# A change to a kernel

A Trainium2 kernel in raw Bass. Each change is traced through the code before it is run; then its result is given, and at the end why.

## The inputs

From the reference program:

~~~python
D_MODEL = 1024
BATCH = 1
SEQ = 1024
DEPTH = 1
SSM_GROUP = 16
SSM_STATE = 64
SSM_WIDTH = D_MODEL // 2
SSM_GROUPS = SSM_WIDTH // SSM_GROUP
HEAD_DIM = 64
ATTN_PATTERNS = ((128, 1), (512, 4), (2048, 16))
N_PATTERNS = len(ATTN_PATTERNS)
HEADS_PER_PATTERN = (D_MODEL // 2) // HEAD_DIM
N_ATTN_HEADS = N_PATTERNS * HEADS_PER_PATTERN
ATTN_WIDTH = N_ATTN_HEADS * HEAD_DIM
ATTN_OUT = HEADS_PER_PATTERN * HEAD_DIM
BLOCK = 128
N_IN = SSM_WIDTH + 3 * ATTN_WIDTH + 2 * D_MODEL
D_FF = 2816
CONV_WIDTH = 3
EPS = 1e-6
kernel_name = "hybrid_s5_dilated_attn_convffn"
_drawn_inputs = setup_inputs
def setup_inputs(seed: int = 0) -> dict:
    key = jax.random.key(seed)
    ks = jax.random.split(key, 24)
    f32 = jnp.float32
    def nrm(k, shape, scale):
        return jax.random.normal(k, shape, f32) * scale
    gp = (DEPTH, SSM_GROUPS, SSM_STATE)
    return {
        'x': nrm(ks[0], (BATCH, SEQ, D_MODEL), 1.0),
        'norm_mix_g': 1.0 + nrm(ks[1], (DEPTH, D_MODEL), 0.02),
        'w_in': nrm(ks[2], (DEPTH, D_MODEL, N_IN), D_MODEL ** -0.5),
        'ssm_lambda_re': -0.5 * jnp.exp(nrm(ks[3], gp, 0.05)),
        'ssm_lambda_im': jnp.broadcast_to(jnp.pi * jnp.arange(SSM_STATE, dtype=f32), gp) + nrm(ks[4], gp, 0.01),
        'ssm_log_dt': jax.random.uniform(ks[5], (DEPTH, SSM_GROUPS), f32, math.log(1e-3), math.log(1e-1)),
        'ssm_b_re': nrm(ks[6], (DEPTH, SSM_GROUPS, SSM_STATE, SSM_GROUP), (2 * SSM_GROUP) ** -0.5),
        'ssm_b_im': nrm(ks[7], (DEPTH, SSM_GROUPS, SSM_STATE, SSM_GROUP), (2 * SSM_GROUP) ** -0.5),
        'ssm_c_re': nrm(ks[8], (DEPTH, SSM_GROUPS, SSM_GROUP, SSM_STATE), SSM_STATE ** -0.5),
        'ssm_c_im': nrm(ks[9], (DEPTH, SSM_GROUPS, SSM_GROUP, SSM_STATE), SSM_STATE ** -0.5),
        'ssm_d': nrm(ks[10], (DEPTH, SSM_WIDTH), 1.0),
        'glu_w_val': nrm(ks[11], (DEPTH, SSM_WIDTH, D_MODEL), SSM_WIDTH ** -0.5),
        'glu_w_gate': nrm(ks[12], (DEPTH, SSM_WIDTH, D_MODEL), SSM_WIDTH ** -0.5),
        'q_norm_g': 1.0 + nrm(ks[13], (DEPTH, HEAD_DIM), 0.02),
        'k_norm_g': 1.0 + nrm(ks[14], (DEPTH, HEAD_DIM), 0.02),
        'w_attn_up': nrm(ks[15], (DEPTH, ATTN_OUT, D_MODEL), ATTN_OUT ** -0.5),
        'w_out': nrm(ks[16], (DEPTH, D_MODEL, D_MODEL), D_MODEL ** -0.5),
        'norm_ffn_g': 1.0 + nrm(ks[17], (DEPTH, D_MODEL), 0.02),
        'ffn_w_gate': nrm(ks[18], (DEPTH, D_MODEL, D_FF), D_MODEL ** -0.5),
        'ffn_w_up': nrm(ks[19], (DEPTH, D_MODEL, D_FF), D_MODEL ** -0.5),
        'ffn_conv_w': nrm(ks[20], (DEPTH, CONV_WIDTH, D_FF), CONV_WIDTH ** -0.5),
        'ffn_conv_b': nrm(ks[21], (DEPTH, D_FF), 0.01),
        'ffn_w_down': nrm(ks[22], (DEPTH, D_FF, D_MODEL), D_FF ** -0.5),
    }
def setup_inputs(seed=0):
    import zlib
    import numpy as np
    out = dict(_drawn_inputs(seed))
    spreads = {}
    factors = {'norm_mix_g': 6.747,
     'ssm_lambda_re': 8.0,
     'ssm_lambda_im': 2.804,
     'ssm_log_dt': 2.904,
     'ssm_b_re': 3.929,
     'ssm_b_im': 3.977,
     'ssm_c_re': 3.93,
     'ssm_c_im': 4.009,
     'q_norm_g': 8.0,
     'k_norm_g': 8.0,
     'norm_ffn_g': 3.701,
     'ffn_conv_b': 8.0}
    for name, (base, spread) in spreads.items():
        noise = np.random.default_rng([zlib.crc32(name.encode()), seed]).standard_normal(out[name].shape)
        drawn = base * np.exp(spread * noise) if base else spread * noise
        out[name] = __import__('jax').numpy.asarray(drawn.astype(out[name].dtype))
    for name, factor in factors.items():
        out[name] = (out[name] * factor).astype(out[name].dtype)
    return out
~~~

## The kernel

This version passes the check below. Parts that the changes do not touch are left out, as marked.

~~~python
from contextlib import ExitStack
import numpy as np
import concourse.bass as bass
from concourse import mybir
F32 = mybir.dt.float32
F32R = mybir.dt.float32r
ALU = mybir.AluOpType
ACT = mybir.ActivationFunctionType
P = 128
T = 1024
D = 1024
KC = D // P
HT = 512
DH = 64
HEADS = 8
HP = HEADS // 2
DIL = (1, 4, 16)
NPAT = len(DIL)
# ... lines 19 to 25 left out
CH = 8
NCH = T // CH
GB = 8
# ... lines 29 to 44 left out
B_ALOOP, B_AEND, B_U3 = 3, 33, 39
B_E1, B_E2, B_F, B_G, B_D, B_END = 40, 56, 72, 80, 84, 106
# ... lines 47 to 50 left out
        self.eng, self.sem, self.base, self.n = eng, sem, 0, 0
    def link(self, ins):
        self.n += 1
        ins.then_inc(self.sem, 1)
        self.eng.wait_ge(self.sem, self.base + self.n)
# ... lines 56 to 61 left out
def bass_hybrid_block(nc, xT, wblocks, wup, masks, consts, gmix, gffn, gqk, lam, bmat, cmat, dsk, cw, smallc, out):
    ctx = ExitStack()
    with ctx:
        def sem(name):
            return ctx.enter_context(nc.semaphore(name))
        def tensors(stack):
            return lambda name, shape, dt=F32: stack.enter_context(nc.sbuf_tensor(name, shape, dt))
        u_scr = nc.dram_tensor("u_scr", [SSM_W, T], F32).ap()
        y_scr = nc.dram_tensor("y_scr", [SSM_W, T], F32).ap()
        o_scr = nc.dram_tensor("o_scr", [HP, P, T], F32).ap()
# ... lines 72 to 77 stand in the diff
        ident, blk_ones, ones = cst_s[:, 0], cst_s[:, 1], cst_s[:, 2]
        small = sb("small", [P, 3])
        sgn, gns, epsc = small[:, 0:1], small[:, 1:2], small[:, 2:3]
# ... lines 81 to 91 left out
        sb = tensors(ctx)
# ... lines 93 to 99 left out
        sb = tensors(ctx)
# ... lines 101 to 112 left out
        sb = tensors(ctx)
# ... lines 114 to 116 left out
        sb = tensors(h_stack)
        hhi = sb("hhi", [P, KC, T], F32R)
        hlo = sb("hlo", [P, KC, T], F32R)
        with ExitStack() as s:
# ... lines 121 to 128 left out
            run_n = sb("run_n", [P, T])
            run_z = sb("run_z", [P, T])
            num = sb("num", [P, T])
            ab_h0 = sb("ab_h0", [P, 2, HT])
            t_num = sb("t_num", [P, 2, HT])
            t_z = sb("t_z", [P, HT])
# ... lines 135 to 137 left out
        with ExitStack() as s:
            sb = tensors(s)
            sb("over_a", [P, 9 * T + T + 2 * T + 4 * T + 4 * HT + HT])
            mask = [sb(f"mask{g}", [P, 2, 256]) for g in range(NPAT)]
# ... lines 142 to 152 stand in the diff
                pr = sb("pr", [P, 12, NGROUP])
                er = sb("er", [P, 9, NGROUP])
# ... lines 155 to 158 left out
            ab = (ab_h0, ab_h1)
# ... lines 160 to 224 left out
        with ExitStack() as s:
# ... lines 226 to 230 left out
            osb = sb("osb", [P, KC // 2, T])
            fhi = sb("fhi", [P, 2, T], F32R)
# ... lines 233 to 239 stand in the diff
        hi_done, lo_done = sem("hi_done"), sem("lo_done")
        groups = sem("groups")
        gm_in, gq_in, gqk_done, xadd_done, gpre = (sem(x) for x in ("gm_in", "gq_in", "gqk_done", "xadd_done", "gpre"))
        const_in, cst_in, small_in, lam_in, x_in = sem("const_in"), sem("cst_in"), sem("small_in"), sem("lam_in"), [sem(f"x_in{i}") for i in range(KC)]
        dve_c, act_c, pool_c, waits = sem("dve_c"), sem("act_c"), sem("pool_c"), sem("waits")
        xsq_done, rs_done, ssx_done = sem("xsq_done"), sem("rs_done"), sem("ssx_done")
        prep_a, prep_b = sem("prep_a"), sem("prep_b")
        rot_done, rt_out = sem("rot_done"), sem("rt_out")
        rq_done, rden_done = sem("rq_done"), sem("rden_done")
        pev, sq_done, ss_done, rn_done, nrm_done = (sem(x) for x in ("pev", "sq_done", "ss_done", "rn_done", "nrm_done"))
# ... lines 250 to 255 stand in the diff
        o_ready, pool_dma, u_out = sem("o_ready"), sem("pool_dma"), sem("u_out")
        o_in, osplit = [sem(f"o_in{i}") for i in range(HP - 1)], sem("osplit")
# ... lines 258 to 267 left out
        t2_done, kt_ev, ln_done = sem("t2_done"), sem("kt_ev"), sem("ln_done")
# ... lines 269 to 297 left out
        def half(ap, h):
            return ap[:, h * HT:(h + 1) * HT]
# ... lines 300 to 303 left out
        def natural(ap, g, h):
            dil = DIL[g]
            v = ap.rearrange("p (i r) -> p r i", r=dil)
            return half(ap, h).rearrange("p (r i) -> p r i", r=1) if dil == 1 else v[:, h * dil // 2:(h + 1) * dil // 2, :]
        def split2(ap, g):
            dil = DIL[g]
            return ap.rearrange("p (r i) -> p r i", r=1 if dil == 1 else dil // 2)
# ... lines 311 to 326 left out
        def _(sp_):
            def load(n, src, par, cols=1024, first=False):
                if not first:
                    sp_.wait_ge(lo_done, n - 1)
                sp_.dma_start(raw[par][:, 0:cols], src).then_inc(loaded[par], 16)
# ... lines 332 to 345 left out
            def load_bc(it):
                sp_.dma_start(b_in[:], bmat.rearrange("p a (b g) c -> b p a g c", g=GB)[it]).then_inc(bc_in, 16)
                sp_.dma_start(c_in[:], cmat.rearrange("p a (b g) c -> b p a g c", g=GB)[it]).then_inc(bc_in, 16)
            def load_uu(it):
                for n in range(CH):
                    sp_.dma_start(uu[GC * n:GC * (n + 1)],
                                  u_scr.rearrange("(b g c) (j k) -> j b c g k", g=GB, c=GC, k=NCH)[CH - 1 - n, it]).then_inc(u_in, 16)
            def load_rt(it):
# ... lines 354 to 369 stand in the diff
            save_u(HP - 1)
            sp_.wait_ge(u_out, 16 * HP + 1)
            load_uu(0)
            load(B_E1 + 2, wup[0], 0, HT)
# ... lines 374 to 380 left out
            sp_.wait_ge(o_ready, 2 * HP)
# ... lines 382 to 506 left out
        def _(pool):
            chain = Chain(pool, pool_c)
            def lo(n, par, cols=1024):
                pool.wait_ge(hi_done, n + 1)
                pool.tensor_tensor(wlo[par][:, 0:cols], raw[par][:, 0:cols], whi[par][:, 0:cols].bitcast(F32),
                                   ALU.subtract).then_inc(lo_done, 1)
# ... lines 513 to 537 left out
            def ssm_ratio():
# ... lines 539 to 546 left out
                link(tt(pr[:, 9], pr[:, 9], li, ALU.mult))
                link(tt(pr[:, 11], pr[:, 11], pr[:, 9], ALU.subtract))
                link(tt(pr[:, 11], pr[:, 11], pr[:, 3], ALU.mult))
# ... lines 550 to 556 stand in the diff
                    last = pool.tensor_scalar(dst[:].rearrange("p g n -> p n g"), src[:], f, None, ALU.mult)
                last.then_inc(prep_b, 1)
            def seeds(hp):
                pool.wait_ge(prep_b, 2)
# ... lines 561 to 570 left out
            def ublock(hp, n):
                rotations(16, NCH)
                pool.sem_inc(rot_done, 1)
            def tb_table(it):
# ... lines 575 to 581 left out
                pool.sem_inc(tb_done, 1)
            def c_table(it, dst, x, y, lo_, n, done):
# ... lines 584 to 589 left out
                pool.sem_inc(done, 1)
# ... lines 591 to 600 left out
            def first():
                pool.memset(rt0[:, :, 0, 0], 1.0)
                pool.memset(rt0[:, :, 1, 0], 0.0)
                pool.sem_inc(rt_out, 1)
# ... lines 605 to 618 left out
                qk_scale(0, 0, 0, 2)
                qk_scale(0, 0, 0, 3)
# ... lines 621 to 626 stand in the diff
                nm = natural(num[:, :], ag, h)
                pool.wait_ge(d_read, 2 * a + h + 2)
                pool.tensor_tensor(nm, nm, split2(t_num[:, h, :], ag), ALU.add).then_inc(merged, 1)
            def normalise(ag, hp, h):
                nm = natural(num[:, :], ag, h)
                pool.wait_ge(merged, hpc(hp, ag) + h + 3)
                pool.wait_ge(rz_done, 2 * hp + h + 1)
                pool.tensor_tensor(nm, nm, natural(run_z[:, :], ag, h), ALU.mult).then_inc(o_ready, 1)
            def slot(n, g, b, a, ag, hp):
                par0 = {0: 0, 1: 1, 2: 0}.get(g)
                for j in range(12):
                    if n is not None and j % 4 == 0:
                        k = j // 4 + 1
# ... lines 640 to 662 stand in the diff
                    if n is None and j == 0:
                        lo(B_E1, 0)
                        pool.wait_ge(prep_b, 2)
                        tb_table(0)
                    if n is None and j == 4:
                        lo(B_E1 + 1, 1)
                        g_table(0)
                        gp_table(0)
            def hpc(hp, ag):
                return 4 * hp + 2 * (ag - 1)
            pool.sem_inc(merged, 2)
# ... lines 674 to 700 left out
            pool.sem_inc(z_done, 2)
            with pool.Fori(0, KC) as m:
# ... lines 703 to 706 left out
                for h in range(2):
# ... lines 708 to 710 left out
                    pool.tensor_tensor(half(zt[:, m, :], h), t2[:, h, :], half(zb2[:], h), ALU.add).then_inc(z_done, 1)
# ... lines 712 to 716 left out
            pool.sem_inc(acc_done, 1)
# ... lines 718 to 727 left out
            def rest(i, u, u_par):
                pool.wait_ge(hi_p, SLOTS * u + i)
                pool.tensor_tensor(piece[i][1], weights(u_par)[i], piece[i][0].bitcast(F32), ALU.subtract).then_inc(lo_p, 1)
# ... lines 731 to 738 left out
            def lo_down(n, par):
                pool.wait_ge(hi_done, n + 1)
                pool.tensor_tensor(dlo[par][:], raw[par][:], dhi[par][:].bitcast(F32), ALU.subtract).then_inc(lo_done, 1)
# ... lines 742 to 745 left out
        def _(pe):
# ... lines 747 to 758 left out
            def sum_squares(n, gi):
                pe.wait_ge(sq_done, 4 * n + gi + 1)
                nc.tensor.matmul(b_nb[:], blk_ones, sq[:, gi % 2, :], start=True, stop=True).then_inc(ss_done, 1)
            def first():
# ... lines 763 to 788 left out
                for i in range(4):
# ... lines 790 to 793 left out
                    if i:
                        pe.wait_ge(ln_done, i)
# ... lines 796 to 810 left out
            def slot(n, g, b, a, ag, hp):
                par0 = {0: 0, 1: 1, 2: 0}.get(g)
                for j in range(12):
# ... lines 814 to 825 left out
                        if part == 1:
                            last.then_inc(groups, 1)
# ... lines 828 to 834 stand in the diff
                                pe.wait_ge(vev_done, 2 * a + 1)
                            for c in range(4):
                                last = nc.tensor.transpose(b_nb[:, c * P:(c + 1) * P], vt[:, (4 * j + c) * P:(4 * j + c + 1) * P], ident)
                            last.then_inc(vt_done, 1)
                    if n is not None and j in (2, 4, 6, 8):
                        gi = (j - 2) // 2
                        if gi == 0:
                            pe.wait_ge(vev_done, 2 * a + 2)
# ... lines 843 to 859 stand in the diff
                        else:
                            pe.wait_ge(tev, 8 * a + 8)
                        for s_ in range(4):
                            last = nc.tensor.transpose(b_t[:, s_ * P:(s_ + 1) * P], stat[h][:, HT + s_ * P:HT + (s_ + 1) * P], ident)
                        last.then_inc(dt_done, 1)
                    if a is not None:
                        if j in (0, 2, 4, 6):
                            if j == 0:
                                pe.wait_ge(nrm_done, 4 * a + 4)
                            else:
                                pe.wait_ge(smx_done, 4 * a + j // 2)
                            for s_ in (j, j + 1):
                                s0 = keys(ag, s_)
                                for x in range(2):
                                    r = slice(DH * x, DH * (x + 1))
                                    last = nc.tensor.matmul(b_s[x][:, 256 * (s_ % 2) + s0:256 * (s_ % 2) + 256],
                                                            qn[ag][r, s_ * P:(s_ + 1) * P],
                                                            kn[ag][r, (s_ - 1) * P + s0:(s_ + 1) * P], start=True, stop=True)
                            last.then_inc(s_done, 1)
                        if j in (4, 6, 8, 10):
# ... lines 880 to 885 stand in the diff
                                    r = slice(DH * x, DH * (x + 1))
                                    for kb in range(k0, 2):
                                        c = (2 * x + kb) * P
                                        last = nc.tensor.matmul(b_o[s_ // 4][r, (s_ % 4) * P:(s_ % 4 + 1) * P], vv[ag][:, s_ - 1 + kb, r],
                                                                ptr[:, s_ % 2, c:c + P], start=kb == k0, stop=kb == 1)
                                last.then_inc(pv_done, 1)
# ... lines 892 to 906 stand in the diff
            def tables(it, first=False):
                pe.wait_ge(tb_done, it + 1)
                if not first:
                    pe.wait_ge(y_ev, 2 * it)
                for sub in range(2):
                    for q4 in range(4):
                        gl = 4 * sub + q4
                        last = nc.tensor.transpose(bank[4 + sub][:, q4 * P:(q4 + 1) * P], tb[:, gl].rearrange("p n c -> p (n c)"), ident)
# ... lines 915 to 933 left out
            def chunk_outputs(it):
# ... lines 935 to 937 left out
                for sub in range(2):
                    for q4 in range(4):
                        gl = 4 * sub + q4
                        ps = bank[4 + sub][:, q4 * P:(q4 + 1) * P]
# ... lines 942 to 951 left out
            def up(m, par, h):
# ... lines 953 to 974 left out
            pe.wait_ge(smx_done, 4 * 12)
            gate(1, 1, 0, 0, bank[3])
            gate(1, 1, 0, 1, bank[3])
            pe.wait_ge(d_read, 2 * 12 + 1)
# ... lines 979 to 1114 left out
            def down(idx, par, start=False, stop=False, free=None):
                ready(B_D + idx)
                for c in range(2):
                    pe.wait_ge(fs_lo, 2 * idx + c + 1)
                    for m in range(4):
                        for h in range(2):
# ... lines 1121 to 1129 left out
                            x, y, ps = half(fhi[:, c, :], h), half(flo[:, c, :], h), dbank(m, h)[:]
# ... lines 1131 to 1145 left out
        def _(act):
# ... lines 1147 to 1154 left out
            act.activation(pr[:, 0], lam_s[:, 2], ACT.Exp).then_inc(prep_a, 1)
            act.wait_ge(prep_b, 1)
# ... lines 1157 to 1159 left out
            for k in range(KC):
                act.wait_ge(x_in[k], 16)
                act.activation(hhi[:, k, :], x0[:, k, :], ACT.Copy, scale=gm[:, k:k + 1]).then_inc(hhi_done, 1)
# ... lines 1163 to 1170 left out
            def rms(rs, banks, n):
                for h in range(2):
                    act.wait_ge(ssx_done, n + h + 1)
                    chain.link(act.activation(half(rs[:], h), banks[h][:], ACT.Ln, scale=1.0 / D, bias=epsc))
                    act.activation(half(rs[:], h), half(rs[:], h), ACT.Exp, scale=-0.5).then_inc(rs_done, 1)
# ... lines 1176 to 1181 left out
            def rnorm(n, gi, free):
# ... lines 1183 to 1185 left out
                act.activation(rn[:, gi % 2, :], b_nb[:], ACT.Ln, scale=1.0 / DH, bias=epsc).then_inc(ln_done, 1)
                act.wait_ge(ln_done, 4 * n + gi + 1)
                if gi >= 2:
                    act.activation(rn[:, gi % 2, :], rn[:, gi % 2, :], ACT.Exp, scale=-0.5).then_inc(rn_done, 1)
                    return
                act.activation(rn[:, gi % 2, :], rn[:, gi % 2, :], ACT.Exp, scale=-0.5).then_inc(rq_done, 1)
                act.wait_ge(rq_done, 2 * n + gi + 1)
                act.activation(rn[:, gi % 2, :], rn[:, gi % 2, :], ACT.Copy, scale=gq[:, 0:1]).then_inc(rn_done, 1)
# ... lines 1194 to 1206 left out
            def reciprocal_z(hp, ag, h):
                nz = natural(run_z[:, :], ag, h)
# ... lines 1209 to 1216 stand in the diff
                        s_ = j - 2
                        act.wait_ge(t_done, 8 * a + s_ + 1)
                        src, dst = (x.rearrange("p (h q) -> p h q", h=2)[:, :, keys(ag, s_):] for x in (b_t[:], ptr[:, s_ % 2, :]))
                        act.activation(dst, src, ACT.Copy).then_inc(tev, 1)
                    if n is not None and j in (2, 4, 6, 8):
                        rnorm(n, (j - 2) // 2, True)
                    if a is not None and j in (0, 2, 4, 6):
                        act.wait_ge(smx_done, 4 * a + j // 2 + 1)
                        for s_ in (j, j + 1):
# ... lines 1226 to 1243 stand in the diff
                act.activation(half(zb[p][:], h), half(zb[p][:], h), ACT.Sigmoid).then_inc(sg_done, 1)
            def e1(it, first=False, last=False):
# ... lines 1246 to 1249 left out
                for sub in range(2):
# ... lines 1251 to 1255 left out
                    act.activation(w1p[:, r, NST:], v[:, :, 0:NST], ACT.Copy, scale=-1.0).then_inc(w1_done, 1)
# ... lines 1257 to 1260 left out
                act.activation(kt[:, 4:8], bank[7][0:GC, :].rearrange("p (g s) -> p g s", s=P), ACT.Copy).then_inc(kt_ev, 1)
# ... lines 1262 to 1272 left out
                for h in range(2):
# ... lines 1274 to 1277 left out
                    for sub in range(2):
                        act.wait_ge(y_done, 2 * it + sub + 1)
                        act.activation(w1p[:, 4 * sub:4 * sub + 4], bank[4 + sub][:].rearrange("p (g s) -> p g s", s=P),
                                       ACT.Copy).then_inc(y_ev, 1)
# ... lines 1282 to 1285 left out
            act.sem_inc(sg_done, 2)
# ... lines 1287 to 1294 left out
            for q in range(HP):
# ... lines 1296 to 1301 left out
                act.activation(yhi[:, q, :], gt[:, q % 2, :], ACT.Copy).then_inc(ysplit_hi, 1)
            def z_hi(k):
                act.wait_ge(z_done, 2 * k + 4)
                act.activation(hhi[:, k, :], zt[:, k, :], ACT.Copy).then_inc(zs_hi, 1)
# ... lines 1306 to 1348 left out
            def copy(dst, i):
                act.activation(dst, pbank(i), ACT.Copy).then_inc(copied, 1)
# ... lines 1351 to 1417 left out
        def _(dve):
            V = nc.vector
            chain = Chain(dve, dve_c)
            link = chain.link
            TT = V.tensor_tensor
            def hi(n, par, cols=1024, need=None):
# ... lines 1424 to 1426 left out
                V.tensor_copy(whi[par][:, 0:cols], raw[par][:, 0:cols]).then_inc(hi_done, 1)
            def ring_use(n, par):
# ... lines 1429 to 1435 stand in the diff
            dve.sem_inc(t2_done, 2)
            dve.sem_inc(x1_done, 4)
            dve.sem_inc(ff_done, 4)
# ... lines 1439 to 1453 left out
            V.tensor_scalar(pr[:, 5], pr[:, 4], 0.5, None, ALU.mult).then_inc(prep_b, 1)
# ... lines 1455 to 1457 left out
            V.reciprocal(pr[:, 3], pr[:, 2]).then_inc(rden_done, 1)
            dve.wait_ge(gq_in, 16)
            V.tensor_scalar(gq[:, 0:1], gq[:, 0:1], gq[:, 1:2], DH ** -0.5, ALU.mult, ALU.mult).then_inc(gqk_done, 1)
            hi(0, 0)
            dve.wait_ge(gm_in, 16)
            for k in range(KC):
                dve.wait_ge(hhi_done, k + 1)
                V.scalar_tensor_tensor(hlo[:, k, :], x0[:, k, :], gm[:, k:k + 1], hhi[:, k, :].bitcast(F32),
                                       ALU.mult, ALU.subtract).then_inc(h_lo, 1)
# ... lines 1467 to 1475 left out
            def evict_u(hp, n, h):
                dve.wait_ge(groups, 2 * n + h + 1)
                if h == 0:
                    dve.wait_ge(u_out, 16 * hp + 1)
                TT(utmp[:].rearrange("p j k -> p k j")[:, h * NCH // 2:(h + 1) * NCH // 2, :],
# ... lines 1481 to 1519 stand in the diff
                nz = natural(run_z[:, :], ag, h)
                link(TT(nz, nz, split2(ab[h][:, 0, :], ag), ALU.mult))
                dve.wait_ge(d_read, 2 * a + h + 2)
                link(TT(nz, nz, split2(t_z[:], ag), ALU.add))
                if ag == NPAT - 1:
                    dve.sem_inc(z_sum, 1)
            def gate_in(it, p, h, bk=None):
                dve.wait_ge(groups, 2 * (B_E1 + (4 * it + 2 * p if not isinstance(it, int) or it else p)) + h + 1)
                if not isinstance(it, int) or it:
                    dve.wait_ge(zb_out[p], 16 * it)
                TT(half(zb[p][:], h), (bk or bank[h])[:], half(rs0[:], h), ALU.mult).then_inc(gpre, 1)
# ... lines 1531 to 1545 left out
            def slot(n, g, b, a, ag, hp):
                par0 = {0: 0, 1: 1, 2: 0}.get(g)
                for j in range(12):
# ... lines 1549 to 1553 left out
                    if a is not None and j < 2:
                        dve.wait_ge(vt_done, 2 * a + j + 1)
                        V.tensor_copy(vv[ag][:, 4 * j:4 * j + 4, :].rearrange("p c d -> p (c d)"), b_nb[:]).then_inc(vev_done, 1)
# ... lines 1557 to 1562 stand in the diff
                        for s_ in (j, j + 1):
                            s0 = keys(ag, s_)
                            for x in range(2):
                                last = V.tensor_tensor_reduce(out=sp[:, s_ % 4, x, s0:], in0=b_s[x][:, 256 * (s_ % 2) + s0:256 * (s_ % 2) + 256],
# ... lines 1567 to 1607 stand in the diff
                        link(V.tensor_copy(ohi[:, q, :], o_st[:, q % 2, :]))
                        TT(olo[:, q, :], o_st[:, q % 2, :], ohi[:, q, :].bitcast(F32), ALU.subtract).then_inc(osplit, 1)
                    hi(B_E1 + 2, 0, HT, need=2 * (B_E1 + 1))
            stage_a(dve, first, slot, ublock)
            dve.wait_ge(o_ready, 2 * HP)
            link(V.tensor_copy(ohi[:, HP - 1, :], num[:]))
            TT(olo[:, HP - 1, :], num[:], ohi[:, HP - 1, :].bitcast(F32), ALU.subtract).then_inc(osplit, 1)
            dve.wait_ge(osplit, HP)
            V.memset(mm_[:], 0.0).then_inc(mm_zero, 1)
            link(V.memset(zz[:, :, 0], 0.0))
            def gated(it, p, block):
                for h in range(2):
# ... lines 1620 to 1622 left out
                    TT(half(zb[p][:], h), bank[2 + h][:], half(zb[p][:], h), ALU.mult).then_inc(zb_done, 1)
# ... lines 1624 to 1632 left out
            def scan(it):
# ... lines 1634 to 1638 left out
                TT(wt[:], zz[:], rt[:, :, 1, 0:NCH], ALU.mult).then_inc(state_done, 1)
            def y_du(q):
                dve.wait_ge(y_in[q], 32)
                V.scalar_tensor_tensor(yraw[:, q, :], uraw[:, q, :], dsk_s[:, q:q + 1], yraw[:, q, :], ALU.mult, ALU.add).then_inc(ydu, 1)
            def y_lo(q):
                dve.wait_ge(ysplit_hi, q + 1)
                TT(ylo[:, q, :], gt[:, q % 2, :], yhi[:, q, :].bitcast(F32), ALU.subtract).then_inc(ysplit, 1)
# ... lines 1646 to 1681 left out
            def z_lo(k):
                dve.wait_ge(zs_hi, k + 1)
                TT(hlo[:, k, :], zt[:, k, :], hhi[:, k, :].bitcast(F32), ALU.subtract).then_inc(zs_lo, 1)
# ... lines 1685 to 1918 left out
    for hp in range(HP - 1):
# ... lines 1920 to 1966 left out
~~~

## The check

Each version is built for the chip and then run in the instruction-level simulator with its race detector on. The run must end, and the outputs must be finite and agree with the reference within bounds. A version can fail by a data race, a semaphore race, a deadlock, NaN or inf, wrong values, a read of memory that it has not written, or a refusal by the build. The simulator fills memory that was never written with NaN and refuses most reads of bytes that still belong to an earlier tile.

## Change 1, to the kernel above

~~~diff
--- before.py
+++ after.py
@@ -72,6 +72,7 @@
         zb_scr = nc.dram_tensor("zb_scr", [KC, P, T], F32).ap()
         x1_scr = nc.dram_tensor("x1_scr", [KC, P, T], F32).ap()
         ff_scr = nc.dram_tensor("ff_scr", [NF, P, T], F32).ap()
+        stat_scr = nc.dram_tensor("stat_scr", [2, 2, T], F32).ap()
         rt_scr = nc.dram_tensor("rt_scr", [NGROUP, NST, 2, NCH + 1], F32).ap()
         sb = tensors(ctx)
         cst_s = sb("cst_s", [P, 3, P])
@@ -142,11 +143,10 @@
             sq = sb("sq", [P, 2, HT])
             rn = sb("rn", [P, 2, HT])
             mx = sb("mx", [P, 2, 2])
-            negm = sb("negm", [P, 8, 2])
-            den = sb("den", [P, 8, 2])
+            sd = sb("sd", [P, 2, 2, 8])
+            st_t = sb("st_t", [P, P])
             utmp = sb("utmp", [P, CH, NCH])
-            rtmp = sb("rtmp", [P, 2, GB, NCH // 2])
-            hx = sb("hx", [P, T])
+            bmd = sb("bmd", [P, 2, T])
             with ExitStack() as s_prep:
                 sb = tensors(s_prep)
                 lam_s = sb("lam_s", [P, 3, NGROUP])
@@ -233,7 +233,9 @@
             flo = sb("flo", [P, 2, T], F32R)
             ff = sb("ff", [P, NF, T])
         dhi, dlo = (dhi0, whi[1]), (dlo0, wlo[1])
-        stat = [hx[:], rtmp[:].rearrange("p a g k -> p (a g k)")]
+        negm, den = sd[:, 0], sd[:, 1]
+        stat = [bmd[:, h, :] for h in range(2)]
+        LAST = 3 * HP - 1
         bank = [ctx.enter_context(nc.psum_tensor(f"bank{i}", [P, HT], F32)) for i in range(8)]
         b_proj, b_nb, b_s, b_t, b_o = bank[0:2], bank[2], bank[3:5], bank[5], bank[6:8]
         loaded = [sem(f"loaded{i}") for i in range(2)]
@@ -250,6 +252,7 @@
         vt_done, vev_done = sem("vt_done"), sem("vev_done")
         s_done, smx_done, exp_done, t_done, tev, pv_done = (sem(x) for x in ("s_done", "smx_done", "exp_done", "t_done", "tev", "pv_done"))
         mask_in = [sem(f"mask_in{g}") for g in range(NPAT)]
+        st_copied, st_out, sm_in, sz_in = (sem(x) for x in ("st_copied", "st_out", "sm_in", "sz_in"))
         mt_done, dt_done, m_read, d_read, ab_exp, merged, stat_done = (
             sem(x) for x in ("mt_done", "dt_done", "m_read", "d_read", "ab_exp", "merged", "stat_done"))
         z_sum, rz_done, ab_in = sem("z_sum"), sem("rz_done"), sem("ab_in")
@@ -354,16 +357,47 @@
                 for u in range(2):
                     sp_.dma_start(rt[NST * u:NST * (u + 1)],
                                   rt_scr.rearrange("(b g) s a k -> b s g a k", g=GB)[it]).then_inc(rt_in, 16)
+            def spread(a, hp, ag):
+                sp_.wait_ge(st_copied, a + 1)
+                sp_.wait_ge(d_read, 2 * a + 1)
+                if ag == 0 and hp:
+                    sp_.wait_ge(o_ready, 2 * hp)
+                if a == 1:
+                    sp_.wait_ge(prep_b, 2)
+                sp_.dma_start(stat_scr.rearrange("i x (s q) -> (i x s) q", q=P), st_t[0:32, :]).then_inc(st_out, 16)
+                sp_.wait_ge(st_out, 16 * (a + 1))
+                for i, done in enumerate((sm_in, sz_in)):
+                    to = (run_n, run_z)[i][:, :] if ag == 0 else bmd[:, i, :]
+                    for x in range(2):
+                        sp_.dma_start(to[DH * x:DH * (x + 1)], stat_scr[i, x].unsqueeze(0).broadcast_to([DH, T])).then_inc(done, 16)
+            def loop_load(hp, b):
+                load(B_ALOOP + 10 * hp + b, wblocks[B_ALOOP + 10 * hp + b], (b + 1) % 2)
             for hp in range(HP - 1):
-                for b in range(10):
-                    load(B_ALOOP + 10 * hp + b, wblocks[B_ALOOP + 10 * hp + b], (b + 1) % 2)
+                for b in range(3):
+                    loop_load(hp, b)
+                if hp:
+                    spread(3 * hp - 1, hp - 1, 2)
+                for b in range(3, 6):
+                    loop_load(hp, b)
+                spread(3 * hp, hp, 0)
+                for b in range(6, 9):
+                    loop_load(hp, b)
+                spread(3 * hp + 1, hp, 1)
+                loop_load(hp, 9)
                 save_u(hp)
                 sp_.wait_ge(rot_done, hp + 1)
                 for u in range(2):
                     sp_.dma_start(rt_scr[NGROUP // 2 * u:NGROUP // 2 * (u + 1)].rearrange("g s a k -> s g a k")
                                   [:, bass.ds(RSTEP * hp, RB)], rt0[NST * u:NST * (u + 1)]).then_inc(rt_out, 16)
-            for n in range(B_AEND, B_E1 + 1):
+            for n in range(B_AEND, B_AEND + 3):
                 load(n, wblocks[n], n % 2)
+            spread(LAST - 3, HP - 2, 2)
+            for n in range(B_AEND + 3, B_AEND + 6):
+                load(n, wblocks[n], n % 2)
+            spread(LAST - 2, HP - 1, 0)
+            for n in range(B_AEND + 6, B_E1 + 1):
+                load(n, wblocks[n], n % 2)
+            spread(LAST - 1, HP - 1, 1)
             sp_.wait_ge(pv_done, 8 * 11)
             load_bc(0)
             load(B_E1 + 1, wblocks[B_E1 + 1], 1)
@@ -550,7 +584,7 @@
             def ssm_coefficients():
                 by_n = [x[:].rearrange("p g n -> p n g") for x in (ccr, cci)]
                 b = [pr[:, 10 + i].unsqueeze(1).broadcast_to([P, CH, NGROUP]) for i in range(2)]
-                flat = rtmp[:].rearrange("p a g k -> p (a g k)")
+                flat = bmd[:, 0, :]
                 cmul(*by_n, er[:, 0:CH], ei[:, 0:CH], *b, flat[:, 0:CH * NGROUP].rearrange("p (n g) -> p n g", n=CH))
             def ssm_signs():
                 for dst, src, f in ((g_b, ei, -1.0), (g_c, ei, sgn), (g_d, er, -1.0)):
@@ -621,6 +655,8 @@
                 ssm_signs()
             def rescale(ag, hp, h):
                 nm = natural(num[:, :], ag, h)
+                if ag == 2:
+                    pool.wait_ge(merged, hpc(hp, 2) + 2)
                 pool.wait_ge(ab_exp, hpc(hp, ag) + h + 1)
                 chain.link(pool.tensor_tensor(nm, nm, split2(ab[h][:, 0, :], ag), ALU.mult))
             def weigh(a, ag, hp, h):
@@ -640,23 +676,22 @@
                         lo(b + k, (par0 + k) % 2)
                     if n is not None and j in (3, 5, 7, 9):
                         qk_scale(n, g, b, (j - 3) // 2)
-                    if a and ag == 0 and j == 0:
-                        weigh(a - 1, 2, hp - 1, 1)
-                    if a and ag == 0 and j == 5:
-                        normalise(2, hp - 1, 1)
+                    if a and ag != 1 and j in (4, 6):
+                        pg, ph, h = (ag + 2) % 3, hp - (ag == 0), j // 2 - 2
+                        rescale(pg, ph, h)
+                        weigh(a - 1, pg, ph, h)
+                    if a and ag == 0 and j in (7, 10):
+                        normalise(2, hp - 1, j == 10)
+                    if a and ag == 0 and j == 10:
                         pool.wait_ge(o_ready, 2 * hp)
                         pool.dma_start(o_scr[hp - 1], num[:]).then_inc(pool_dma, 16)
-                    if a is not None and ag > 0 and j in (10, 11):
+                    if g == 2 and j == 11 and hp < HP - 1:
+                        lo(b + 4, 0)
+                    if n is None and j in (10, 11):
                         h = j - 10
-                        if g == 2 and h and hp < HP - 1:
-                            lo(b + 4, 0)
                         rescale(ag, hp, h)
-                        if ag == 1 or n is None or h == 0:
-                            weigh(a, ag, hp, h)
-                        if ag == 2 and n is None:
-                            normalise(ag, hp, h)
-                        elif ag == 2 and h:
-                            normalise(ag, hp, 0)
+                        weigh(a, ag, hp, h)
+                        normalise(ag, hp, h)
                     if ag == 0 and j == 11 and hp < HP - 1:
                         seeds(hp)
                         rotations(1, 16)
@@ -828,7 +863,8 @@
                     if a is not None:
                         if j in (0, 1):
                             if j == 0:
-                                pe.wait_ge(m_read, 2 * a + 1)
+                                if a:
+                                    pe.wait_ge(st_copied, a)
                                 pe.wait_ge(ln_done, 4 * a + 4)
                                 pe.wait_ge(pev, vgroups(ag, hp))
                             else:
@@ -843,17 +879,15 @@
                         else:
                             pe.wait_ge(ln_done, 4 * n + gi)
                         sum_squares(n, gi)
-                    if a is not None and j in (9, 11):
+                    if n is None and j in (9, 11):
                         h = (j - 9) // 2
-                        pe.wait_ge(stat_done, 2 * a + h + 1)
+                        pe.wait_ge(stat_done, h + 1)
                         if h:
-                            pe.wait_ge(m_read, 2 * a + 2)
-                        elif n is not None:
-                            pe.wait_ge(ln_done, 4 * n + 4)
+                            pe.wait_ge(m_read, 1)
                         for s_ in range(4):
                             last = nc.tensor.transpose(b_nb[:, s_ * P:(s_ + 1) * P], stat[h][:, s_ * P:(s_ + 1) * P], ident)
                         last.then_inc(mt_done, 1)
-                    if a is not None and j in (10, 11):
+                    if n is None and j in (10, 11):
                         h = j - 10
                         if h:
                             pe.wait_ge(d_read, 2 * a + 2)
@@ -880,6 +914,8 @@
                             for s_ in (j - 4, j - 3):
                                 if s_ == 0:
                                     pe.wait_ge(vev_done, 2 * a + 2)
+                                if a and s_ % 4 == 0:
+                                    pe.wait_ge(d_read, 2 * a + s_ // 4)
                                 pe.wait_ge(tev, 8 * a + s_ + 1)
                                 k0 = keys(ag, s_) // P
                                 for x in range(2):
@@ -892,15 +928,16 @@
                         if 2 <= j < 10:
                             s_ = j - 2
                             pe.wait_ge(exp_done, 8 * a + s_ + 1)
-                            if s_ == 0:
-                                pe.wait_ge(d_read, 2 * a + 1)
-                            else:
+                            if a or s_:
                                 pe.wait_ge(tev, 8 * a + s_)
                             for x in range(2):
                                 for kb in range(keys(ag, s_) // P, 2):
                                     c = (2 * x + kb) * P
                                     last = nc.tensor.transpose(b_t[:, c:c + P], sp[:, s_ % 4, x, kb * P:(kb + 1) * P], ident)
                             last.then_inc(t_done, 1)
+                        if n is not None and j == 9:
+                            pe.wait_ge(ln_done, 4 * n + 4)
+                            nc.tensor.transpose(b_nb[0:32, 0:P], sd[:].rearrange("p i x s -> p (i x s)"), ident).then_inc(mt_done, 1)
             def vgroups(ag, hp):
                 return 20 * hp + {0: 6, 1: 12, 2: 18}[ag]
             stage_a(pe, first, slot, ublock)
@@ -1209,8 +1246,13 @@
                 act.wait_ge(z_sum, 2 * hp + h + 1)
                 chain.link(act.activation(nz, nz, ACT.Ln))
                 act.activation(nz, nz, ACT.Exp, scale=-1.0).then_inc(rz_done, 1)
+            def weights_exp(ag, hp, h):
+                act.wait_ge(ab_in, 4 * hp + 2 * (ag - 1) + h + 1)
+                act.activation(ab[h][:], ab[h][:], ACT.Exp).then_inc(ab_exp, 1)
             def slot(n, g, b, a, ag, hp):
                 for j in range(12):
+                    if a and ag != 1 and j in (3, 4):
+                        weights_exp((ag + 2) % 3, hp - (ag == 0), j - 3)
                     if n is not None and j % 2 and j < 8:
                         square(n, g, b, j // 2)
                     if a is not None and 2 <= j < 10:
@@ -1226,18 +1268,21 @@
                             s0 = keys(ag, s_)
                             for x in range(2):
                                 last = act.activation(sp[:, s_ % 4, x, s0:], sp[:, s_ % 4, x, s0:], ACT.Exp,
-                                                      bias=negm[:, s_, x:x + 1], accum_out=den[:, s_, x:x + 1])
+                                                      bias=negm[:, x, s_:s_ + 1], accum_out=den[:, x, s_:s_ + 1])
                             last.then_inc(exp_done, 1)
                     if a is not None and j == 8 and hp < HP - 1:
                         act.dma_start(mask[ag][:], masks[ag, hp + 1]).then_inc(mask_in[ag], 16)
-                    if a is not None and ag and j >= 10:
-                        h = j - 10
-                        act.wait_ge(ab_in, 4 * hp + 2 * (ag - 1) + h + 1)
-                        act.activation(ab[h][:], ab[h][:], ACT.Exp).then_inc(ab_exp, 1)
-                        if ag == NPAT - 1 and h:
+                    if a is not None and n is not None and j == 10:
+                        act.wait_ge(mt_done, a + 1)
+                        if a:
+                            act.wait_ge(st_out, 16 * a)
+                        act.activation(st_t[0:32, :], b_nb[0:32, 0:P], ACT.Copy).then_inc(st_copied, 1)
+                    if a and ag == 0 and j in (5, 8):
+                        reciprocal_z(hp - 1, NPAT - 1, j == 8)
+                    if n is None and j >= 10:
+                        weights_exp(ag, hp, j - 10)
+                        if j == 11:
                             reciprocal_z(hp, ag, 0)
-                    if a and ag == 0 and j == 3:
-                        reciprocal_z(hp - 1, NPAT - 1, 1)
             stage_a(act, first, slot, ublock)
             def sigmoid_b(it, p, h):
                 act.wait_ge(gpre, 4 * it + 2 * p + h + 1)
@@ -1429,7 +1474,6 @@
                 if isinstance(n, int):
                     return n // 2 + 1
                 return (n - par) // 2 + 1
-            dve.sem_inc(m_read, 1)
             dve.sem_inc(d_read, 1)
             dve.sem_inc(u_out, 1)
             dve.sem_inc(zb_done, 2)
@@ -1481,39 +1525,40 @@
                    b_proj[h][:].rearrange("p (k j) -> p k j", j=CH), half(rs0[:], h).rearrange("p (k j) -> p k j", j=CH),
                    ALU.mult).then_inc(pev, 1)
             def ublock(hp, n):
-                a = 3 * hp + 1
-                merge_psum(a, 1, hp, 1)
-                evict_u(hp, n, 0)
-                merge_z(a, 1, hp, 1)
-                evict_u(hp, n, 1)
+                for h in range(2):
+                    evict_u(hp, n, h)
             def merge_max(a, ag, hp, h):
-                dve.wait_ge(mt_done, 2 * a + h + 1)
-                nn, ps = natural(run_n[:, :], ag, h), split2(b_nb[:], ag)
                 if ag == 0:
-                    V.tensor_copy(nn, ps).then_inc(m_read, 1)
                     return
+                if a == LAST:
+                    dve.wait_ge(mt_done, LAST + h + 1)
+                else:
+                    dve.wait_ge(sm_in, 32 * (a + 1))
+                nn, new = natural(run_n[:, :], ag, h), split2(b_nb[:] if a == LAST else half(bmd[:, 0, :], h), ag)
                 down, up = (split2(ab[h][:, i, :], ag) for i in range(2))
                 if a == 1 and h == 0:
                     dve.wait_ge(prep_b, 2)
                 dve.wait_ge(merged, 4 * hp + 2 * (ag - 1) + h + 1)
-                dve.wait_ge(m_read, 2 * a + h + 1)
-                link(TT(up, nn, ps, ALU.subtract))
-                TT(nn, nn, ps, ALU.min).then_inc(m_read, 1)
+                link(TT(up, nn, new, ALU.subtract))
+                link(TT(nn, nn, new, ALU.min))
+                if a == LAST:
+                    dve.sem_inc(m_read, 1)
                 link(V.tensor_scalar(down, up, -1.0, 0.0, ALU.mult, ALU.min))
                 V.tensor_scalar(up, up, 0.0, None, ALU.min).then_inc(ab_in, 1)
             def merge_psum(a, ag, hp, h):
-                nm, nz = natural(num[:, :], ag, h), natural(run_z[:, :], ag, h)
                 dve.wait_ge(pv_done, 8 * a + 4 * h + 4)
-                dve.wait_ge(dt_done, 2 * a + h + 1)
+                if a == LAST:
+                    dve.wait_ge(dt_done, h + 1)
+                else:
+                    dve.wait_ge(sz_in, 32 * (a + 1))
                 if ag == 0:
                     if h == 0:
                         dve.wait_ge(pool_dma, 16 * (hp + 1))
-                    V.tensor_copy(nm, split2(b_o[h][:], ag))
-                    V.tensor_copy(nz, split2(b_t[:], ag)).then_inc(d_read, 1)
+                    V.tensor_copy(natural(num[:, :], ag, h), split2(b_o[h][:], ag)).then_inc(d_read, 1)
                     return
                 dve.wait_ge(ab_exp, 4 * hp + 2 * (ag - 1) + h + 1)
                 TT(t_num[:, h, :], b_o[h][:], ab[h][:, 1, :], ALU.mult)
-                TT(t_z[:], b_t[:], ab[h][:, 1, :], ALU.mult).then_inc(d_read, 1)
+                TT(t_z[:], b_t[:] if a == LAST else half(bmd[:, 1, :], h), ab[h][:, 1, :], ALU.mult).then_inc(d_read, 1)
             def merge_z(a, ag, hp, h):
                 if ag == 0:
                     return
@@ -1557,6 +1602,8 @@
                     if a is not None and j in (0, 2, 4, 6):
                         if j == 0:
                             dve.wait_ge(mask_in[ag], 16 * (hp + 1))
+                            if a:
+                                dve.wait_ge(mt_done, a)
                         dve.wait_ge(s_done, 4 * a + j // 2 + 1)
                         dve.sem_inc(waits, 1)
                         dve.wait_ge(h_lo, KC)
@@ -1567,41 +1614,44 @@
                                                               in1=mask[ag][:, x, s0:], scale=1.0, scalar=-3e38, op0=ALU.add, op1=ALU.max,
                                                               accum_out=mx[:, s_ % 2, x:x + 1])
                         link(last)
-                        V.tensor_scalar(negm[:, j:j + 2, :], mx[:], -1.0, None, ALU.mult).then_inc(smx_done, 1)
-                    if a and (ag < 2 or n is None) and j == 0:
-                        merge_psum(a - 1, (ag + 2) % 3, hp - (ag == 0), 1)
-                    if a is not None and j == 11:
+                        V.tensor_scalar(negm[:, :, j:j + 2].rearrange("p x s -> p s x"), mx[:], -1.0, None, ALU.mult).then_inc(smx_done, 1)
+                    if n is None and j == 11:
                         merge_psum(a, ag, hp, 0)
                     if n is not None and j % 2 and (j > 1 or a is None):
                         evict(g, b, j // 2, b_proj[j // 2 % 2])
                     if n is not None and a is not None and j == 1:
                         hi(b + 1, (par0 + 1) % 2, need=2 * b)
-                    if a and (ag < 2 or n is None) and j == 1:
-                        merge_z(a - 1, (ag + 2) % 3, hp - (ag == 0), 1)
+                    if a:
+                        last_step = a - 1, (ag + 2) % 3, hp - (ag == 0)
+                        if j in (1, 2):
+                            merge_max(*last_step, j - 1)
+                        if j in (3, 5):
+                            merge_psum(*last_step, j == 5)
+                        if j in (3, 6):
+                            merge_z(*last_step, j == 6)
                     if n is None and j == 0:
                         hi(B_E1, 0, need=2 * B_U3)
                     if n is None and j in (2, 4):
                         evict_u(hp, B_U3, j // 2 - 1)
                     if n is None and j == 4:
                         hi(B_E1 + 1, 1, need=2 * B_E1)
-                    if a is not None and j in (8, 9):
+                    if n is None and j in (8, 9):
                         h = j - 8
                         dve.wait_ge(exp_done, 8 * a + 4 * h + 4)
                         for i, x in enumerate((negm, den)):
                             last = V.tensor_copy(half(stat[h], i).rearrange("p (s h d) -> p s h d", h=2, d=DH),
-                                                 x[:, 4 * h:4 * h + 4, :].unsqueeze(3).broadcast_to([P, 4, 2, DH]))
+                                                 x[:, :, 4 * h:4 * h + 4].rearrange("p x s -> p s x").unsqueeze(3).broadcast_to([P, 4, 2, DH]))
                         last.then_inc(stat_done, 1)
                     if g == 2 and j == 11 and hp < HP - 1:
                         hi(b + 4, 0, need=2 * (b + 3))
                     if n is None and j >= 10:
                         gate_in(0, 0, j - 10)
-                    if a is not None and j >= 10:
+                    if n is None and j >= 10:
                         merge_max(a, ag, hp, j - 10)
-                    if a is not None and j == 11:
+                    if n is None and j == 11:
                         merge_z(a, ag, hp, 0)
-                        if n is None:
-                            merge_psum(a, ag, hp, 1)
-                            merge_z(a, ag, hp, 1)
+                        merge_psum(a, ag, hp, 1)
+                        merge_z(a, ag, hp, 1)
                 if n is None:
                     for q in range(HP - 1):
                         dve.wait_ge(o_in[q], 16)
~~~

### Trace

1. The diff, hunk by hunk.
 - DRAM `stat_scr [2,2,T]` is added.
 - `negm`/`den` become views of `sd [P,2,2,8]`. `st_t [P,P]` and `bmd [P,2,T]` come in; `rtmp` and `hx` go. `stat` moves to `bmd`.
 - Semaphores `st_copied`, `st_out`, `sm_in`, `sz_in` are added.
 - SP gains `spread`, placed between block loads.
 - Pool: scratch moves to `bmd[:, 0]`; rescale, weigh and normalise now all run in the slot after their own, except in the last slot.
 - PE: one 32-row transpose of `sd` into `b_nb` per step; the old stat transposes remain only for `n is None`; waits on `b_o` and `b_t` change.
 - ACT: `weights_exp` at j 3 and 4, the `st_t` copy at j 10, reciprocals at j 5 and 8.
 - DVE: the `m_read` seed goes; the merges of a-1 run at j 1 to 6; `negm` and `den` are reindexed.

2. Shapes. `sd` flattens to 32 columns, (i x s). Its transpose fills `b_nb[0:32, 0:P]`, ACT copies that to `st_t[0:32]`, and the store pattern `(i x s) q` agrees. `stat_scr[i, x]` is 1024 values in s*128+q order, spread over partitions 64x to 64x+63. The old expansion gave the same layout. For ag 0 the dilation is 1, so landing directly in `run_n` and `run_z` equals natural order. The output `negm[:, :, j:j+2]` viewed as p s x matches `mx[:, s_%2, x]`. Each `accum_out` is [P,1]. ACT reads PSUM and DMA touches only SBUF and DRAM, so the operands are legal.

3. Is `sd` complete when transposed, and safe to overwrite? PE at j=9 handles s_=7 first, with `exp_done` at 8a+8, covering all `den` writes; those exps waited on `smx_done`, covering `negm`. The next slot's DVE waits `mt_done, a` at j=0 before writing `negm`, and ACT's `den` follows through `smx_done`. Closed both ways.

4. `b_nb`. The `sd` transpose waits `ln_done, 4 * n + 4`, after the fourth norm read. The next vt transposes wait `st_copied, a`, which counts steps 0 to a-1. For a=0 no copy precedes. In the last slot the stat transposes wait `stat_done`, which DVE signals after its vv copies in strict FIFO. Closed.

5. Do the counts at the end agree? `mt_done` is 11 after steps 0 to 10; LAST=11 waits 12 and 13. `m_read` starts at 0, becomes 1 in `merge_max` h=0, and PE asks for 1. `dt_done` asks for 1 and 2. `d_read` is 1+22=23 before the last step; h=0 makes 24, as PE's `2 * a + 2` asks, and the end makes 25, matching `2 * 12 + 1`.

6. `b_o` and `b_t`. PV for s_=0 waits `d_read` 2a, which is 1+2(a-1)+1: half 0 of a-1 has been read. s_=4 waits 2a+1. For a=5 those are 10 and 11. `b_t` now has only ACT as reader in ordinary slots, and `tev, 8 * a` covers the previous step's last read. At a=0, s_=0 the removed wait was for 1, already met by the seed.

7. Can SP block a load needed to release a spread? hp=0: blocks 3 to 5 are g=1 and 6 to 8 are g=2. Loads through 8 need `lo(6)`, issued at j=8 of slot a=0; `spread(0)` then waits for the copy at j=10. Loads 9 to 11 need `lo(9)` at j=8 of slot a=1; `spread(1)` follows. Load 12 needs `lo(10)` at j=11. Middle, hp=1: loads 13 to 15 need `lo(13)` at j=8 of slot a=2, then `spread(2)`. End: 33 to 35, spread 8; 36 to 38, spread 9; 39 and 40, spread 10. No load needed by a spread's own slot stands behind that spread.

8. Can the engines wait in a ring? Slot a with ag 2: DVE `merge_max` j 1 and 2 gives `ab_in`; ACT `weights_exp` j 3 and 4; DVE `merge_psum` j 3 and 5; Pool j 4 and 6; PE's PV at j 4 needs DVE j 3. PE issues the S matmuls of j=4 before that PV. In slot ag 0, DVE's z sums at j 3 and 6 precede ACT's j 5 and 8 and Pool's j 7 and 10; `o_ready` then releases `spread(3hp)`. Each edge points backwards in j.

9. Reuse of `num`, `ab`, `t_num`. `merged` starts at 2. Rescale for ag 2 waits 4hp+4, meaning both ag 1 weighs are done; normalise waits 4hp+h+5. `merge_max` at 4hp+2(ag-1)+h+1 waits for the previous weigh on that half, hence for its reads of `ab[h]` and `t_num[:, h]`. `t_z` is single, but the linked `merge_z` at j=3 precedes the j=5 write. The copy into `num` waits `pool_dma`.

10. `bmd`, `run_n`, `run_z`. `spread(a)` needs `d_read` 2a+1, so both halves of a-1 are merged; for ag 0 it also needs `o_ready` 2hp. Pool's scratch use of `bmd[:, 0]` is covered by `prep_b` 2 at a=1, the first write to `bmd`. Readers wait for full `sm_in` and `sz_in` totals, 32(a+1), so partial increments cannot satisfy them early.

11. `stat_scr` reuse: does anything hold `spread(1)`'s store until `spread(0)`'s broadcasts have read? For ag 0 `merge_max` returns before any `sm_in` wait; only `sz_in, 32` is waited on, in `merge_psum`, which leads to `d_read` 3. The `sm` DMAs have no wait of their own. All four have identical 64-row shapes on SP. The Trainium skill's DMA page gives k=16 for such a shape, and states that a later descriptor's completion on one engine's queue guarantees earlier ones have finished reading. Sixteen engines finishing `sz` therefore imply the `sm` reads ended. That is order by queue, not by semaphore; a stricter detector could object. `run_n` itself is read only after `sm_in` 64.

12. Space: 8320 bytes per partition leave (`negm`, `den`, `rtmp`, `hx`) and 8832 enter, growth 512. Overlays and other users of the removed names stand in left-out lines and are not judged.

13. Forecast: counts, layouts and waits close. The riskiest new access is the rewrite of `stat_scr` after an ag 0 step, closed by `sp_.wait_ge(d_read, 2 * a + 1)` through `sz_in` and the queue's read order. A pass is expected, with a data race there as the main alternative.

Verdict before the run: it passes the check (chance of passing: 64 in 100).

### Result

The version passed the check. It also gave the right result on a Trainium2 chip.

## Why change 1 passed

A near version failed with a data race:

~~~text
RaceCondition: Single-core race (core 0)
READ(num) without proper synchronization with prior op WRITE(num) which is Pool instruction #323, but this READ is only synchronized with Pool instructions through #322.
Prior Instruction I-1491 :  PL TensorTensor wait:S[d_read]>=23 out=[dt.float32@num_set+2:[[1024, 128], [1, 2], [4, 256]]] in=[dt.float32@num_set+2:[[1024, 128], [1, 2], [4, 256]], dt.float32@t_num_set+512:[[1024, 128], [1, 512]]] op=AluOpType.add  update:S[merged]++1
[cut]
~~~

From that version to this one:

~~~diff
--- before.py
+++ after.py
@@ -656,4 +656,6 @@
             def rescale(ag, hp, h):
                 nm = natural(num[:, :], ag, h)
+                if ag == 2:
+                    pool.wait_ge(merged, hpc(hp, 2) + 2)
                 pool.wait_ge(ab_exp, hpc(hp, ag) + h + 1)
                 chain.link(pool.tensor_tensor(nm, nm, split2(ab[h][:, 0, :], ag), ALU.mult))
~~~

The weak place is the Pool's `num`. In the last slot `rescale(ag, hp, h)` for ag 2 follows the ag 1 merge on the same engine. At dilation 16, half 0 takes residues 0 to 7, which include columns that both dilation-4 halves write.

For h=0 its `ab_exp` wait reaches back, through ACT and `ab_in`, to DVE's `merge_max`. That waits only for `merged` 4hp+3: the seed 2, 4hp earlier weighs and the first ag 1 weigh. The second weigh stays unordered.

The added `pool.wait_ge(merged, hpc(hp, 2) + 2)` asks for 4hp+4, both weighs, and only `weigh` adds to `merged` after the seed.

The near version lacks that line. Its message names a write of `num` at dilation 4, offset 2, waiting `S[d_read]>=23`. Since 2a+h+2 is 23 with h=1, a is 10: `weigh` of ag 1, half 1, in the last group, where the wait asks for 16. The READ is not named; likely it is `rescale` of ag 2, h=0, ordered only through #322, likely the linked rescale before that weigh.

With that reader, the check's rule is that a later Pool read needs a wait or an explicit drain even behind a Pool write. Both operands span 128 partitions; the near version's effect on a chip is not run.

The trace in hindsight. The forecast was right. Step 9 decided it: `Rescale for ag 2 waits 4hp+4` recounts to seed 2 plus 4hp+2 weighs, so both ag 1 weighs have finished. It did not add that `ab_exp` alone reaches only 4hp+3, and step 13 put the greatest risk on `stat_scr` instead.

Step 8's last sentence is not exact: `merge_psum` for h=0 at j=3 waits for the `ab_exp` that ACT gives at the same j=3. That exp waits for DVE's `ab_in` of j=1, so no ring follows and the step's conclusion stands. 

The pass settles for the checker step 11's open doubt, that the `stat_scr` rewrite is held by queue read order for the `sm_in` broadcasts; the right result on the chip is one run and proves no order. Step 7's pairing of blocks with slots rests on the left-out `stage_a`. Step 12 left the overlays unjudged, and the build accepted them.

To carry over. When a merge is moved or its waits regrouped, count for each in-place update on the Pool whether its waits cover every earlier Pool write to overlapping columns; where the dilation changes between steps, a wait for the earlier half does not cover the later one.
